# A change to a kernel

A Trainium2 kernel in Tile for eight cores. Each change is traced through the code before it is run; then its result is given, and at the end why.

## The inputs

From the reference program:

~~~python
D_MODEL = 1024
BATCH = 1
SEQ = 512
DEPTH = 1
CONV_GROUPS = 8
ATTN_HEADS = 8
HEAD_DIM = D_MODEL // (CONV_GROUPS + ATTN_HEADS)
CONV_WIDTH = CONV_GROUPS * HEAD_DIM
ATTN_WIDTH = ATTN_HEADS * HEAD_DIM
MIX_WIDTH = CONV_WIDTH + ATTN_WIDTH
IN_WIDTH = 3 * CONV_WIDTH + 3 * ATTN_WIDTH
CONV_K = 3
MOBA_BLOCK = 256
MOBA_TOPK = 3
ATTN_Q_CHUNK = 64
PEER_HEADS = 8
PEER_NKEYS = 128
PEER_N_EXPERTS = PEER_NKEYS * PEER_NKEYS
PEER_DKEY = 256
PEER_TOPK = 16
PEER_TOKEN_CHUNK = 128
NORM_EPS = 1e-6
NEG_INF = -1e30
kernel_name = "hybrid_conv_moba_peer_block"
_drawn_inputs = setup_float32
def setup_float32(seed: int = 0) -> dict:
    key = jax.random.key(0)
    ks = jax.random.split(key, 16)
    D = D_MODEL
    def nrm(k, shape, scale):
        return jax.random.normal(k, shape, jnp.float32) * scale
    return {
        "x": nrm(ks[0], (BATCH, SEQ, D), 1.0),
        "c": nrm(ks[1], (BATCH, D), 1.0),
        "ada_w": nrm(ks[2], (DEPTH, D, 6 * D), 0.5 * D ** -0.5),
        "ada_b": nrm(ks[3], (DEPTH, 6 * D), 0.02),
        "mix_pre_gain": 1.0 + nrm(ks[4], (DEPTH, D), 0.02),
        "mix_post_gain": 1.0 + nrm(ks[5], (DEPTH, D), 0.02),
        "w_in": nrm(ks[6], (DEPTH, D, IN_WIDTH), D ** -0.5),
        "conv_w": nrm(ks[7], (DEPTH, CONV_K, CONV_WIDTH), CONV_K ** -0.5),
        "group_gain": 1.0 + nrm(ks[8], (DEPTH, MIX_WIDTH), 0.02),
        "w_out": nrm(ks[9], (DEPTH, MIX_WIDTH, D), MIX_WIDTH ** -0.5),
        "ffn_pre_gain": 1.0 + nrm(ks[10], (DEPTH, D), 0.02),
        "ffn_post_gain": 1.0 + nrm(ks[11], (DEPTH, D), 0.02),
        "peer_wq": nrm(ks[12], (DEPTH, D, PEER_HEADS * PEER_DKEY), D ** -0.5),
        "peer_keys": nrm(ks[13], (DEPTH, PEER_HEADS, 2, PEER_NKEYS, PEER_DKEY // 2), (PEER_DKEY // 2) ** -0.5),
        "peer_u": nrm(ks[14], (DEPTH, PEER_N_EXPERTS, D), D ** -0.5),
        "peer_v": nrm(ks[15], (DEPTH, PEER_N_EXPERTS, D), D ** -0.5),
    }
def setup_float32(seed=0):
    import zlib
    import numpy as np
    out = dict(_drawn_inputs(seed))
    spreads = {}
    factors = {}
    for name, (base, spread) in spreads.items():
        noise = np.random.default_rng([zlib.crc32(name.encode()), seed]).standard_normal(out[name].shape)
        drawn = base * np.exp(spread * noise) if base else spread * noise
        out[name] = __import__('jax').numpy.asarray(drawn.astype(out[name].dtype))
    for name, factor in factors.items():
        out[name] = (out[name] * factor).astype(out[name].dtype)
    return out
def setup_inputs():
    return {k: jnp.asarray(v).astype(jnp.bfloat16) for k, v in setup_float32(0).items()}
~~~

## The kernel

This version passes the check below.

~~~python
import numpy as np
import ml_dtypes
from concourse import mybir
import concourse.bass as bass
FP = mybir.dt.float32
BF = mybir.dt.bfloat16
FR = mybir.dt.float32r
U32 = mybir.dt.uint32
AF = mybir.ActivationFunctionType
ALU = mybir.AluOpType
AX = mybir.AxisListType
GRP = [list(range(8))]
EPS = 1e-6
ALL = ("core_a", "core_b", "hbm")
def input_shard_spec():
    return {
        "x": (None, ALL, None),
        "peer_wq": (None, None, ALL),
        "peer_keys": (None, ALL, None, None, None),
        "peer_u": (None, ALL, None),
        "peer_v": (None, ALL, None),
    }
def _consts():
    p = np.arange(128)
    ident = np.eye(128)
    mask = np.where(p[None, :] <= p[:, None], 0.0, -1e30)
    blk = (p[:, None] // 64 == p[None, :] // 64).astype(np.float64)
    selb = np.zeros((128, 4, 64))
    for b in range(4):
        for m in range(64):
            j, bb = m // 4, m % 4
            if bb == b:
                selb[np.arange(8) * 16 + j, b, m] = 1.0
    same = (p[:, None] // 4 == p[None, :] // 4).astype(np.float64)
    return np.concatenate([ident, mask, blk, same, selb.reshape(128, 256)], axis=1).astype(ml_dtypes.bfloat16)
def kernel(tc, ins, outs):
    nc = tc.nc
    V, S, T, P, D = nc.vector, nc.scalar, nc.tensor, nc.gpsimd, nc.sync
    pid = nc.partition_id()
    PE, ACT, DVE = mybir.EngineType.PE, mybir.EngineType.Activation, mybir.EngineType.DVE
    def cc(stream, out, in_, **kw):
        with tc.collective(replica_groups=GRP, shared_outs=[out], sems=1, stream=stream) as c:
            (recv,) = c.sems
            inc = c.remote_dma_broadcast_einops(out, in_, remote_sem=recv, **kw)
            c.wait_inc(recv, inc, acquire=[out])
    def cc_many(stream, sends):
        with tc.collective(
            replica_groups=GRP, shared_outs=[o for o, _, _ in sends], sems=len(sends), stream=stream
        ) as c:
            inc = [
                c.remote_dma_broadcast_einops(o, i, remote_sem=r, **kw) for (o, i, kw), r in zip(sends, c.sems)
            ]
            for (o, _, _), r, n in zip(sends, c.sems, inc):
                c.wait_inc(r, n, acquire=[o])
    def gate(dma, on):
        tc.add_manual_dep(
            dma.ins, on.ins.name,
            mybir.DependencyInfo(mybir.DependencyClass.Sync, mybir.DependencyReason.DATA), reason="load order",
        )
    psp = tc.psum_pool(name="psum", bufs=6)
    ps = psp.__enter__()
    def bank(shape, dt=FP):
        return ps.tile(shape, dt, name="bank", tag="b")
    def ubank(shape, dt=FP):
        return ps.tile(shape, dt, name="ubank", tag="u", bufs=2)
    keepc = tc.sbuf_pool(name="keep", bufs=1)
    kp = keepc.__enter__()
    cst = kp.tile([128, 3 * 128 + 256], BF, name="cst")
    ident = kp.tile([128, 128], BF, name="ident")
    mask = cst[:, 0:128]
    selb = cst[:, 384:640].rearrange("p (b m) -> p b m", b=4)
    identf = kp.tile([128, 128], FP, name="identf")
    blk = cst[:, 128:256]
    ones = kp.tile([128, 128], BF, name="ones")
    samef = kp.tile([128, 128], FP, name="samef")
    io = kp.tile([128, 128, 16], BF, name="io")
    sel = kp.tile([128, 16], BF, name="sel")
    uv = [kp.tile([128, 2, 1024], BF, name=f"u{i}", tag=f"uv{i}") for i in range(8)]
    uT = kp.tile([128, 8, 2048], BF, name="uT", tag="uT")
    wqr = kp.tile([128, 8, 256], FR, name="wqr")
    kT = kp.tile([128, 2, 128], FR, name="kT")
    x1n = kp.tile([64, 4, 256], FP, name="x1n")
    gp2n = kp.tile([64, 256], FP, name="gp2n")
    x1 = kp.tile([128, 8, 64], FP, name="x1")
    h2b = [kp.tile([128, 4, 64], BF, name=f"h2b{h}") for h in range(2)]
    h2l = [kp.tile([128, 4, 64], BF, name=f"h2l{h}") for h in range(2)]
    h2bg = [kp.tile([128, 8, 4, 64], BF, name=f"h2bg{h}") for h in range(2)]
    h2lg = [kp.tile([128, 8, 4, 64], BF, name=f"h2lg{h}") for h in range(2)]
    gp2 = kp.tile([128, 8], FP, name="gp2")
    g2x = kp.tile([128, 2, 16, 4], FP, name="g2x")
    x1x = kp.tile([128, 2, 64, 4], FP, name="x1x")
    epsb = kp.tile([128, 1], FP, name="epsb")
    ctab = nc.inline_tensor(_consts(), name="ctab")
    mixc = tc.sbuf_pool(name="mix", bufs=1)
    mx = mixc.__enter__()
    ms = tc.manual_schedule(engines={PE, ACT, DVE, mybir.EngineType.SP, mybir.EngineType.Pool})
    ms.__enter__()
    vc = mx.tile([8, 128], BF, name="vc")
    va = mx.tile([56, 128], BF, name="va")
    vb = mx.tile([64, 128], BF, name="vb")
    rows = lambda ap: ap.rearrange("(a b) -> a b", b=128)
    xo = mx.tile([64, 1024], BF, name="xo")
    S.dma_start(out=vc[:], in_=rows(ins["c"][0]))
    S.dma_start(out=xo[:], in_=ins["x"][0])
    S.dma_start(out=ident[:], in_=ctab[:, 0:128])
    S.dma_start(out=va[0:8, :], in_=rows(ins["mix_pre_gain"][0]))
    S.dma_start(out=va[8:56, :], in_=rows(ins["ada_b"][0]))
    S.preload_act_table_set("natural_log_exp_and_others")
    V.memset(vb[:], 0.0)
    V.memset(epsb[:], EPS)
    V.memset(ones[:], 1.0)
    wadav = ins["ada_w"][0].rearrange("(k p) n -> p k n", p=128)
    wa = [mx.tile([128, 4, 256], BF, name=f"wa{h}") for h in range(2)]
    for h in range(2):
        D.dma_start(out=wa[h][:], in_=wadav[:, 4 * h : 4 * h + 4, bass.ds(pid * 256, 256)])
    wi = mx.tile([128, 8, 6, 64], BF, name="wi")
    winv = ins["w_in"][0].rearrange("(k p) (s r n) -> p k s r n", p=128, s=6, r=8)
    def wload(slot, sec):
        return D.dma_start(
            out=wi[:, :, slot, :], in_=winv[:, :, sec, bass.ds(pid, 1), :].rearrange("p k o n -> p k (o n)")
        )
    for slot, sec in ((1, 3), (3, 4), (0, 1), (2, 2)):
        wload(slot, sec)
    bulk = []
    def load(out, in_, on=None):
        d = D.dma_start(out=out, in_=in_)
        if len(bulk) > 2:
            gate(d, bulk[-3])
        if on is not None:
            gate(d, on)
        bulk.append(d)
    uview = ins["peer_u"][0].rearrange("(i p) d -> p i d", p=128)
    vview = ins["peer_v"][0].rearrange("(i p) d -> p i d", p=128)
    wb = mx.tile([128, 8, 512], BF, name="wb")
    wo = mx.tile([128, 8, 1024], BF, name="wo")
    wov = ins["w_out"][0].rearrange("(h r p) d -> h p r d", h=2, r=8)
    wq = mx.tile([128, 8, 256], BF, name="wq")
    keys = mx.tile([128, 2, 128], BF, name="keys")
    P.dma_start(out=vb[0:8, :], in_=rows(ins["mix_post_gain"][0]))
    P.dma_start(out=vb[8:16, :], in_=rows(ins["ffn_pre_gain"][0]))
    P.dma_start(out=vb[16:24, :], in_=rows(ins["ffn_post_gain"][0]))
    gg2 = ins["group_gain"][0].rearrange("(h r p) -> h r p", h=2, r=8)
    for h in range(2):
        P.dma_start(out=vb[24:32, h * 64 : (h + 1) * 64], in_=gg2[h])
    P.dma_start(out=vb[32:56, 0:64], in_=ins["conv_w"][0].rearrange("k (r p) -> (k r) p", r=8))
    P.iota(io[:], pattern=[[1, 128], [0, 16]], base=0, channel_multiplier=0, allow_small_or_imprecise_dtypes=True)
    P.tensor_copy(sel[:], ident[:, bass.ds(pid * 16, 16)])
    ups = {}
    def ut_t(i, bk):
        ups[i] = bk([128, 8, 128], BF)
        for k in range(8):
            T.transpose(ups[i][:, k, :], uv[i // 2][:, i % 2, k * 128 : (k + 1) * 128], ident[:])
    def ut_e(i, h, f):
        f(uT[:, h * 4 : h * 4 + 4, i * 128 : (i + 1) * 128], ups[i][:, h * 4 : h * 4 + 4, :])
    def ut(i, engs):
        ut_t(i, ubank)
        for h in range(2):
            ut_e(i, h, V.tensor_copy if engs[h] == "v" else S.copy)
    def warm(n, bk=ubank):
        wp = bk([128, 128])
        for _ in range(n):
            T.matmul(wp[:], ident[:], ident[:], start=True, stop=True)
    ss = mx.tile([64, 1], FP, name="ss")
    rs = mx.tile([64, 1], FP, name="rs")
    junk = mx.tile([64, 1024], BF, name="junk")
    xn = mx.tile([64, 1024], BF, name="xn")
    V.scalar_tensor_tensor(junk[:], xo[:], 1.0, xo[:], op0=ALU.mult, op1=ALU.mult, accum_out=ss[:])
    cps0 = ubank([128, 8], BF)
    T.transpose(cps0[:], vc[:], ident[0:8, 0:8])
    sg = mx.tile([128, 8], FP, name="sg")
    S.activation(sg[:], cps0[:], AF.Exp, scale=-1.0)
    S.activation(rs[:], ss[:], AF.Ln, scale=1.0 / 1024, bias=epsb[0:64])
    S.activation(rs[:], rs[:], AF.Exp, scale=-0.5)
    V.tensor_scalar_add(sg[:], sg[:], 1.0)
    V.reciprocal(sg[:], sg[:])
    V.tensor_mul(sg[:], cps0[:], sg[:])
    sc = mx.tile([128, 8, 2], BF, name="sc")
    V.tensor_copy(sc[:, :, 0], sg[:])
    V.tensor_sub(sc[:, :, 1], sg[:], sc[:, :, 0])
    V.tensor_scalar_mul(xn[:], xo[:], rs[:])
    def matvec(w, nb, name):
        mps = ubank([128, nb, 2])
        for i in range(nb):
            for k in range(8):
                T.matmul(mps[:, i, :], w(k)[:, i * 128 : (i + 1) * 128], sc[:, k, :], start=(k == 0), stop=(k == 7))
        mown = mx.tile([128, nb], FP, name=name)
        return mown, V.tensor_reduce(mown[:], mps[:], axis=AX.X, op=ALU.add)
    warm(19)
    m1o, m1i = matvec(lambda k: wa[k // 4][:, k % 4], 2, "m1o")
    xnT = [bank([128, 4, 64], BF) for _ in range(2)]
    for k in range(8):
        T.transpose(xnT[k // 4][:, k % 4, :], xn[:, k * 128 : (k + 1) * 128], ident[0:64, 0:64])
    xTo = [mx.tile([128, 4, 64], BF, name=f"xTo{h}") for h in range(2)]
    hT = [mx.tile([128, 8, 4, 64], BF, name=f"hT{h}") for h in range(2)]
    V.tensor_copy(xTo[0][:], xnT[0][:])
    S.copy(xTo[1][:], xnT[1][:])
    xop = bank([128, 8, 64], BF)
    for k in range(8):
        T.transpose(xop[:, k, :], xo[:, k * 128 : (k + 1) * 128], ident[0:64, 0:64])
    V.tensor_copy(identf[:], ident[:])
    mod1 = mx.tile([128, 16], FP, name="mod1")
    mod2 = mx.tile([128, 32], FP, name="mod2")
    cc_many(
        "m",
        [(mod1[:].rearrange("p (r i) -> p r i", r=8), m1o[:], dict(repeat="R p i -> S p R i"))]
        + [
            (
                hT[h][:].rearrange("p r k m -> p r (k m)"), xTo[h][:].rearrange("p k m -> p (k m)"),
                dict(repeat="R p f -> S p R f"),
            )
            for h in range(2)
        ],
    )
    vps = ubank([128, 56], BF)
    T.transpose(vps[:], va[:], ident[0:56, 0:56])
    vT = mx.tile([128, 56], FP, name="vT")
    V.tensor_copy(vT[:], vps[:])
    vps2 = ubank([128, 64], BF)
    T.transpose(vps2[:], vb[:], ident[0:64, 0:64])
    vT2 = mx.tile([128, 64], FP, name="vT2")
    ggo = mx.tile([128, 1], FP, name="ggo")
    dcw = mx.tile([64, 3, 64], FR, name="dcw")
    cwo = mx.tile([64, 3], FP, name="cwo")
    warm(18, bank)
    a1 = mx.tile([128, 8], FP, name="a1")
    shb = mx.tile([128, 8], BF, name="shb")
    bia = mx.tile([128, 3], FP, name="bia")
    bq = mx.tile([128, 1], FP, name="bq")
    wis = [mx.tile([128, 4, 64], BF, name=f"wis{k}") for k in range(8)]
    wit = [mx.tile([128, 2, 64], BF, name=f"wit{k}") for k in range(8)]
    V.tensor_add(mod1[:, 8:16], mod1[:, 8:16], vT[:, 16:24])
    a1i = V.scalar_tensor_tensor(a1[:], mod1[:, 8:16], 1.0, vT[:, 0:8], op0=ALU.add, op1=ALU.mult)
    V.tensor_add(shb[:], mod1[:, 0:8], vT[:, 8:16])
    bps = ubank([128, 3])
    def bias(m):
        for k in range(8):
            T.matmul(
                bps[:, m : m + 1], wi[:, k, 2 * m : 2 * m + 2, :].rearrange("p a n -> p (a n)"), shb[:, k : k + 1],
                start=(k == 0), stop=(k == 7),
            )
    for m in range(2):
        bias(m)
    for k in range(8):
        if k in (3, 6):
            S.activation(wis[k][:], wi[:, k, 0:4, :], AF.Copy, scale=a1[:, k : k + 1])
        else:
            V.tensor_scalar_mul(wis[k][:], wi[:, k, 0:4, :], a1[:, k : k + 1])
    V.tensor_copy(bia[:, 0:2], bps[:, 0:2])
    V.tensor_scalar_mul(bq[:], bia[:, 0:1], 0.125)
    v2i = V.tensor_copy(vT2[:], vps2[:])
    S.copy(x1[:], xop[:])
    for k in range(3):
        P.tensor_copy(cwo[:, k : k + 1], vT2[0:64, bass.ds(pid + 32 + k * 8, 1)])
    P.tensor_copy(ggo[:], vT2[:, bass.ds(pid + 24, 1)])
    pt = [bank([128, 512]) for _ in range(3)]
    def proj(m, k):
        return T.matmul(
            pt[m][:].rearrange("p (r n) -> p r n", r=8),
            (wis[k][:, 2 * m : 2 * m + 2] if m < 2 else wit[k][:]).rearrange("p a n -> p (a n)"), hT[k // 4][:, :, k % 4, :], start=(k == 0), stop=(k == 7),
        )
    for h in range(2):
        for m in (1, 0):
            for k in range(4 * h, 4 * h + 4):
                proj(m, k)
    for slot, sec in ((5, 5), (4, 0)):
        gate(wload(slot, sec), a1i)
    load(cst[:], ctab[:, 128:768], on=a1i)
    load(keys[:], ins["peer_keys"][0, 0].rearrange("s n k -> n s k"))
    load(wq[:], ins["peer_wq"][0].rearrange("(k p) n -> p k n", p=128))
    for h in range(2):
        load(wb[:, :, h * 256 : (h + 1) * 256], wadav[:, :, bass.ds(pid * 512 + (2048 + h * 256), 256)])
    for g in range(2):
        for h in range(2):
            load(wo[h * 64 : (h + 1) * 64, g * 4 : g * 4 + 4, :], wov[h, :, g * 4 : g * 4 + 4, :])
    qs = [mx.tile([128, 128 * (3 - 2 * h)], BF, name=f"qs{h}") for h in range(2)]
    gcs = mx.tile([64, 512], FP, name="gcs")
    gbs = mx.tile([64, 512], FP, name="gbs")
    ks = mx.tile([128, 512], BF, name="ks")
    vs = mx.tile([128, 4, 64], BF, name="vs")
    V.tensor_scalar_add(ks[64:128, :], pt[1][64:128, :], bia[64:128, 1:2])
    for k in range(8):
        (V if k < 5 else P).tensor_scalar(wit[k][:], wi[:, k, 4:6, :], a1[:, k : k + 1], None, op0=ALU.mult)
    S.activation(qs[1][64:128, :], pt[0][64:128, 384:512], AF.Identity, scale=0.125, bias=bq[64:128])
    S.activation(qs[0][64:128, :], pt[0][64:128, 0:384], AF.Identity, scale=0.125, bias=bq[64:128])
    S.activation(gcs[:], pt[0][0:64, :], AF.Identity, bias=bia[0:64, 0:1])
    for k in range(3):
        P.tensor_scalar(dcw[:, k, :], ident[0:64, 0:64], cwo[:, k : k + 1], None, op0=ALU.mult)
    P.tensor_copy(samef[:], cst[:, 256:384])
    e64 = mx.tile([128, 64], FP, name="e64")
    P.memset(e64[:], 64.0 * EPS)
    epsc = mx.tile([128, 1], FP, name="epsc")
    P.memset(epsc[:], 0.0)
    P.memset(epsc[0:64, :], EPS)
    dz = mx.tile([128, 4, 128], BF, name="dz")
    P.memset(dz[:], 0.0)
    P.tensor_copy(wqr[:], wq[:])
    sps_ = {}
    def smask(i):
        sps_[i] = (bank if i else ubank)([128, 512])
        T.matmul(sps_[i][:, i * 128 : (i + 1) * 128], ident[:], mask, start=True, stop=False)
    def score(i):
        n = (i + 1) * 128
        qi = qs[1][64:128, :] if i == 3 else qs[0][64:128, i * 128 : n]
        if i:
            T.matmul(sps_[i][:, 0 : i * 128], qi, ks[64:128, 0 : i * 128], start=False, stop=False)
        T.matmul(sps_[i][:, i * 128 : n], qi, ks[64:128, i * 128 : n], start=False, stop=True)
    for i in (3, 2, 1, 0):
        smask(i)
    for i in (3, 2, 1, 0):
        score(i)
    bias(2)
    for k in range(8):
        proj(2, k)
    vT_ = mx.tile([128, 512], BF, name="vT_")
    vp = ubank([128, 4, 64], BF)
    def vtr():
        for t in range(4):
            T.transpose(vp[:, t, :], vT_[64:128, t * 128 : (t + 1) * 128], ident[64:128, 64:128])
    u = mx.tile([64, 514], FR, name="uconv")
    V.memset(u[:, 0:2].bitcast(FP), 0.0)
    nbs, zs, pes, pts, yps = {}, {}, {}, {}, {}
    def smax(i):
        n = (i + 1) * 128
        nb = mx.tile([128, 1], FP, name=f"nb{i}")
        V.tensor_reduce(nb[:], sps_[i][:, 0:n], axis=AX.X, op=ALU.max, negate=True)
        nbs[i] = nb
    def sexp(i):
        n = (i + 1) * 128
        pe = mx.tile([128, 512], BF, name=f"pe{i}")
        z = mx.tile([128, 1], FP, name=f"z{i}")
        S.activation(pe[:, 0:n], sps_[i][:, 0:n], AF.Exp, bias=nbs[i][:], accum_out=z[:])
        zs[i] = z
        pes[i] = pe
    def sdz(i):
        P.tensor_scalar(dz[:, i, 64:128], e64[:], zs[i][:], zs[i][:], op0=ALU.mult, op1=ALU.mult)
    ptp = {}
    def spt(i):
        pp = bank([128, 512], BF)
        for b in range(i + 1):
            T.transpose(pp[:, b * 128 : (b + 1) * 128], pes[i][:, b * 128 : (b + 1) * 128], ident[:])
        ptp[i] = pp
    def sptc(i, eng):
        n = (i + 1) * 128
        pt_ = mx.tile([128, 512], BF, name=f"pts{i}")
        (S.copy if eng == "s" else V.tensor_copy)(pt_[:, 0:n], ptp[i][:, 0:n])
        pts[i] = pt_
    def spv(i):
        h, o = i // 2, i % 2 * 128
        if h not in yps:
            yps[h] = bank([128, 256])
        for b in range(i + 1):
            T.matmul(
                yps[h][64:128, o : o + 128], vs[:, b, :], pts[i][:, b * 128 : (b + 1) * 128], start=(b == 0), stop=(b == i)
            )
    sq = mx.tile([128, 512], BF, name="sq")
    rg = mx.tile([128, 512], FP, name="rgn")
    yn = mx.tile([128, 512], BF, name="yn")
    gps_ = {}
    def yconv(h):
        c = slice(h * 256, (h + 1) * 256)
        V.tensor_mul(yps[h][0:64, :], cps[0:64, c], gbs[:, c])
    def gnorm_a(h):
        S.activation(sq[:, h * 256 : (h + 1) * 256], yps[h][:], AF.Square)
    def gnorm_z(h):
        gp = bank([128, 256])
        for j in range(2):
            T.matmul(gp[:, j * 128 : (j + 1) * 128], dz[:, 2 * h + j, :], ident[:], start=j == 0, stop=False)
        gps_[h] = gp
    def gnorm_m(h):
        T.matmul(gps_[h][:], blk, sq[:, h * 256 : (h + 1) * 256], start=False, stop=True)
    def gnorm_r(h):
        c = slice(h * 256, (h + 1) * 256)
        S.activation(rg[:, c], gps_[h][:], AF.Ln, scale=1.0 / 64, bias=epsc[:])
        S.activation(rg[:, c], rg[:, c], AF.Exp, scale=-0.5)
    def gnorm_y(h):
        c = slice(h * 256, (h + 1) * 256)
        return V.scalar_tensor_tensor(yn[:, c], yps[h][:], ggo[:], rg[:, c], op0=ALU.mult, op1=ALU.mult)
    def conv():
        cps = bank([128, 512])
        for k in range(3):
            T.matmul(cps[0:64, :], dcw[:, k, :], u[:, k : k + 512], start=(k == 0), stop=(k == 2))
        return cps
    smax(3)
    sexp(3)
    smax(2)
    sexp(2)
    smax(1)
    smax(0)
    V.scalar_tensor_tensor(u[:, 2:514], pt[1][0:64, :], bia[0:64, 1:2], gcs[:], op0=ALU.add, op1=ALU.mult)
    V.tensor_copy(bia[:, 2:3], bps[:, 2:3])
    spt(3)
    sexp(1)
    spt(2)
    sptc(3, "v")
    S.activation(vT_[64:128, :], pt[2][64:128, :], AF.Identity, bias=bia[64:128, 2:3])
    spt(1)
    vtr()
    cps = conv()
    V.tensor_copy(vs[:], vp[:])
    sexp(0)
    sptc(2, "v")
    spt(0)
    sptc(1, "s")
    S.activation(gbs[:], pt[2][0:64, :], AF.Identity, bias=bia[0:64, 2:3])
    sptc(0, "s")
    for i in (3, 2, 1, 0):
        sdz(i)
    spv(3)
    spv(2)
    yconv(1)
    spv(1)
    spv(0)
    yconv(0)
    m2o, _ = matvec(lambda k: wb[:, k], 4, "m2o")
    gnorm_z(1)
    gnorm_z(0)
    gnorm_a(1)
    gnorm_m(1)
    gnorm_a(0)
    gnorm_r(1)
    gnorm_m(0)
    gnorm_y(1)
    gnorm_r(0)
    yni = gnorm_y(0)
    yr = mx.tile([128, 8, 64], BF, name="yr")
    cc_many(
        "y",
        [
            (mod2[:].rearrange("p (r i) -> p r i", r=8), m2o[:], dict(repeat="R p i -> S p R i")),
            (yr[:], yn[:], dict(rearrange="R p (S f) -> S p R f")),
        ],
    )
    for i in range(4):
        load(uv[i][:], uview[:, 2 * i : 2 * i + 2, :], on=yni if i == 0 else None)
    kps = ubank([128, 2, 128], BF)
    for s in range(2):
        T.transpose(kps[:, s, :], keys[:, s, :], ident[:])
    warm(46)
    V.tensor_copy(kT[:], kps[:])
    V.tensor_add(mod2[:], mod2[:], vT[:, 24:56])
    g1, sh2, sc2, g2 = (mod2[:, s * 8 : s * 8 + 8] for s in range(4))
    gp1 = mx.tile([128, 8], FP, name="gp1")
    V.tensor_mul(gp1[:], g1, vT2[:, 0:8])
    a2 = mx.tile([128, 8], FP, name="a2")
    V.scalar_tensor_tensor(a2[:], sc2, 1.0, vT2[:, 8:16], op0=ALU.add, op1=ALU.mult)
    V.tensor_mul(gp2[:], g2, vT2[:, 16:24])
    H = [slice(0, 4), slice(4, 8)]
    ops = [bank([128, 4, 64]) for _ in range(2)]
    s2 = [[mx.tile([128, 4, 64], BF, name=f"sqc{n}{h}") for h in range(2)] for n in range(2)]
    rr = [mx.tile([128, 64], FP, name=f"rc{n}") for n in range(2)]
    bc = lambda a, h: a[:, H[h]].unsqueeze(2).to_broadcast([128, 4, 64])
    rb = lambda r: r[:, None, :].to_broadcast([128, 4, 64])
    t1 = mx.tile([128, 8, 64], FP, name="t1")
    t2 = mx.tile([128, 8, 64], FP, name="t2")
    t3 = mx.tile([128, 8, 64], FP, name="t3")
    for h in range(2):
        for k in range(4):
            for r in range(8):
                kk = h * 4 + k
                T.matmul(ops[h][:, k, :], wo[:, r, kk * 128 : (kk + 1) * 128], yr[:, r, :], start=(r == 0), stop=(r == 7))
        S.activation(s2[0][h][:], ops[h][:], AF.Square)
        V.tensor_tensor(t1[:, H[h]], ops[h][:], bc(gp1, h), op=ALU.mult)
    sp1 = bank([128, 64])
    for k in range(8):
        T.matmul(sp1[:], ones[:], s2[0][k // 4][:, k % 4, :], start=(k == 0), stop=(k == 7))
    S.activation(rr[0][:], sp1[:], AF.Ln, scale=1.0 / 1024, bias=epsb[:])
    S.activation(rr[0][:], rr[0][:], AF.Exp, scale=-0.5)
    for i in range(3):
        ut_t(i, ubank if i < 2 else bank)
    ut_e(0, 0, S.copy)
    sp2 = bank([128, 64])
    for e, c in ((V, slice(0, 5)), (P, slice(5, 8))):
        e.tensor_tensor(
            t1[:, c], t1[:, c], rr[0][:, None, :].to_broadcast([128, c.stop - c.start, 64]), op=ALU.mult
        )
    for h in range(2):
        V.tensor_tensor(x1[:, H[h]], x1[:, H[h]], t1[:, H[h]], op=ALU.add)
        S.activation(s2[1][h][:], x1[:, H[h]], AF.Square)
        for k in range(4):
            T.matmul(sp2[:], ones[:], s2[1][h][:, k, :], start=(h == 0 and k == 0), stop=(h == 1 and k == 3))
    for h in range(2):
        V.tensor_tensor(t2[:, H[h]], x1[:, H[h]], bc(a2, h), op=ALU.mult)
    for h in range(2):
        ut_e(1, h, V.tensor_copy)
    S.activation(rr[1][:], sp2[:], AF.Ln, scale=1.0 / 1024, bias=epsb[:])
    S.activation(rr[1][:], rr[1][:], AF.Exp, scale=-0.5)
    for i in range(3, 8):
        ut_t(i, bank)
    ut_e(0, 1, S.copy)
    for i in range(2, 6):
        for h in range(2):
            ut_e(i, h, S.copy)
    for h in range(2):
        V.tensor_tensor(t2[:, H[h]], t2[:, H[h]], rb(rr[1]), op=ALU.mult)
        V.tensor_tensor(h2b[h][:], t2[:, H[h]], bc(sh2, h), op=ALU.add)
    for h in range(2):
        V.tensor_tensor(t3[:, H[h]], t2[:, H[h]], bc(sh2, h), op=ALU.add)
        V.tensor_tensor(h2l[h][:], t3[:, H[h]], h2b[h][:], op=ALU.subtract)
    for i in range(6, 8):
        for h in range(2):
            ut_e(i, h, V.tensor_copy)
    cc_many(
        "b",
        [
            (
                dst[h][:].rearrange("p r k m -> p r (k m)"), src[h][:].rearrange("p k m -> p (k m)"),
                dict(repeat="R p f -> S p R f"),
            )
            for dst, src in ((h2bg, h2b), (h2lg, h2l))
            for h in range(2)
        ],
    )
    mixc.__exit__(None, None, None)
    ffnc = tc.sbuf_pool(name="ffn", bufs=1, reuse_waits="tile")
    fx = ffnc.__enter__()
    vw = [kp.tile([128, 2, 1024], BF, name=f"vw{i}", tag=f"uv{i}") for i in range(8)]
    def vload(i, on=None):
        load(vw[i][:], vview[:, 2 * i : 2 * i + 2, :], on=on)
    ge = [fx.tile([128, n, 512], BF, name=f"ge{n}") for n in (12, 4)]
    abk = {}
    def amat_k(i, h):
        if h == 0:
            abk[i] = bank([128, 512])
        for k in range(4 * h, 4 * h + 4):
            T.matmul(
                abk[i][:].rearrange("p (r m) -> p r m", r=8), uT[:, k, i * 128 : (i + 1) * 128], h2bg[h][:, :, k % 4, :],
                start=(k == 0), stop=(k == 7),
            )
    def gelu(i):
        S.activation(ge[i // 12][:, i % 12, :], abk[i][:], AF.Gelu_apprx_tanh)
    def amat(i):
        amat_k(i, 0)
        amat_k(i, 1)
        gelu(i)
    h2p = [fx.tile([128, 512], FR, name=f"h2p{k}") for k in range(8)]
    qT = [fx.tile([128, 512], FR, name=f"qT{s}") for s in range(2)]
    def repack(k, eng):
        h = k // 4
        return eng.tensor_tensor(
            h2p[k][:].rearrange("p (r m) -> p r m", r=8), h2bg[h][:, :, k % 4, :], h2lg[h][:, :, k % 4, :], op=ALU.add
        )
    qps = []
    def qproj(k):
        if k == 0:
            qps.extend(bank([128, 512]) for _ in range(2))
        for s in range(2):
            T.matmul(qps[s][:], wqr[:, k, s * 128 : (s + 1) * 128], h2p[k][:], start=(k == 0), stop=(k == 6))
    def qevac():
        for s, f in ((0, S.copy), (1, V.tensor_copy)):
            f(
                qT[s][:].rearrange("p (q r j) -> p q r j", q=4, r=8),
                qps[s][:].rearrange("p (r q j) -> p q r j", r=8, q=4),
            )
    v1 = fx.tile([128, 4, 2, 16], FP, name="v1")
    i16 = fx.tile([128, 4, 2, 16], U32, name="i16")
    cand = fx.tile([128, 4, 80], FP, name="cand")
    t16 = fx.tile([128, 4, 16], FP, name="t16")
    p16 = fx.tile([128, 4, 16], U32, name="p16")
    spb = {}
    def scores(q):
        spb[q] = bank([128, 256])
        for s in range(2):
            T.matmul(
                spb[q][:, s * 128 : (s + 1) * 128], qT[s][:, q * 128 : (q + 1) * 128], kT[:, s, :], start=True, stop=True
            )
    def topk(h):
        tmp = fx.tile([128, 4, 128], FP, name="tmp")
        tmc = fx.tile([128, 2, 80], FP, name="tmc")
        sides = [(2 * h + j, s, spb[2 * h + j][:, s * 128 : (s + 1) * 128]) for j in range(2) for s in range(2)]
        for j in range(2):
            for n, (q, s, src) in list(enumerate(sides))[2 * j : 2 * j + 2]:
                V.max(v1[:, q, s, 0:8], src)
            for n, (q, s, src) in list(enumerate(sides))[2 * j : 2 * j + 2]:
                V.match_replace(tmp[:, n], v1[:, q, s, 0:8], src, -3e38)
            for n, (q, s, src) in list(enumerate(sides))[2 * j : 2 * j + 2]:
                V.max(v1[:, q, s, 8:16], tmp[:, n])
            for n, (q, s, src) in list(enumerate(sides))[2 * j : 2 * j + 2]:
                V.max_index(i16[:, q, s, 0:8], v1[:, q, s, 0:8], src)
                V.max_index(i16[:, q, s, 8:16], v1[:, q, s, 8:16], tmp[:, n])
        qq = (2 * h, 2 * h + 1)
        for q in qq:
            a, b = v1[:, q, 0, :], v1[:, q, 1, :]
            V.tensor_tensor(
                cand[:, q, 0:64].rearrange("p (i j) -> p i j", i=8),
                a[:, 0:8].unsqueeze(2).to_broadcast([128, 8, 8]), b[:, None, 0:8].to_broadcast([128, 8, 8]), op=ALU.add,
            )
            V.tensor_scalar_add(cand[:, q, 64:72], b[:, 8:16], a[:, 0:1])
            V.tensor_scalar_add(cand[:, q, 72:80], a[:, 8:16], b[:, 0:1])
        for q in qq:
            V.max(t16[:, q, 0:8], cand[:, q, :])
        for q in qq:
            V.match_replace(tmc[:, q % 2], t16[:, q, 0:8], cand[:, q, :], -3e38)
        for q in qq:
            V.max(t16[:, q, 8:16], tmc[:, q % 2])
        for q in qq:
            V.max_index(p16[:, q, 0:8], t16[:, q, 0:8], cand[:, q, :])
            V.max_index(p16[:, q, 8:16], t16[:, q, 8:16], tmc[:, q % 2])
    rT = [fx.tile([128, 2, 3, 16], BF, name=f"rT{h}") for h in range(2)]
    def lookup(h):
        qq = slice(2 * h, 2 * h + 2)
        sm = lambda name, dt=FP: fx.tile([128, 2, 16], dt, name=name, bufs=2)
        te, rt = sm("te"), fx.tile([128, 3, 2, 16], BF, name="rt", bufs=2)
        zz = fx.tile([128, 2], FP, name="zz", bufs=2)
        V.tensor_tensor(te[:], t16[:, qq], t16[:, qq, 0:1].to_broadcast([128, 2, 16]), op=ALU.subtract)
        th, tr_ = sm("th"), sm("tr")
        S.activation(th[:], te[:], AF.Tanh, scale=0.5)
        hi, lo, hf, lf, m9, m8 = sm("hi", U32), sm("lo", U32), sm("hf"), sm("lf"), sm("m9"), sm("m8")
        V.tensor_single_scalar(hi[:], p16[:, qq], 3, op=ALU.logical_shift_right)
        V.tensor_single_scalar(lo[:], p16[:, qq], 7, op=ALU.bitwise_and)
        V.tensor_copy(hf[:], hi[:])
        V.tensor_copy(lf[:], lo[:])
        ij = fx.tile([128, 2, 2, 16], BF, name="ij", bufs=2)
        ib = fx.tile([128, 2, 2, 16], BF, name="ib", bufs=2)
        V.tensor_single_scalar(m9[:], hf[:], 9.0, op=ALU.is_equal)
        V.tensor_scalar(m8[:], hf[:], 8.0, 8.0, op0=ALU.is_equal, op1=ALU.mult)
        V.scalar_tensor_tensor(ij[:, 1], hf[:], 9.0, lf[:], op0=ALU.is_lt, op1=ALU.mult)
        V.scalar_tensor_tensor(m9[:], lf[:], 8.0, m9[:], op0=ALU.add, op1=ALU.mult)
        V.scalar_tensor_tensor(hf[:], hf[:], 8.0, hf[:], op0=ALU.is_lt, op1=ALU.mult)
        V.tensor_tensor(ij[:, 1], ij[:, 1], m8[:], op=ALU.add)
        V.tensor_copy(ib[:].rearrange("p s q k -> p q s k"), i16[:, qq])
        V.tensor_tensor(ij[:, 0], hf[:], m9[:], op=ALU.add)
        eq = fx.tile([128, 4, 16, 16], BF, name="eq")
        f4 = lambda t_: t_[:].rearrange("p s q k -> p (s q) k")
        V.tensor_tensor(
            eq[:], io[:, None, 0:16, :].to_broadcast([128, 4, 16, 16]),
            f4(ij).unsqueeze(2).to_broadcast([128, 4, 16, 16]), op=ALU.is_equal,
        )
        V.tensor_tensor(eq[:], eq[:], f4(ib).unsqueeze(3).to_broadcast([128, 4, 16, 16]), op=ALU.mult)
        with nc.allow_low_precision(reason="small integers, one nonzero term"):
            V.tensor_reduce(
                rt[:, 0:2].rearrange("p f q k -> p (f q) k"), eq[:].rearrange("p a m k -> p a k m"), axis=AX.X, op=ALU.add
            )
        V.tensor_scalar(tr_[:], th[:], -1.0, 1.0, op0=ALU.mult, op1=ALU.add)
        V.reciprocal(tr_[:], tr_[:])
        V.scalar_tensor_tensor(te[:], th[:], 1.0, tr_[:], op0=ALU.add, op1=ALU.mult)
        V.tensor_reduce(zz[:], te[:], axis=AX.X, op=ALU.add)
        V.reciprocal(zz[:], zz[:])
        V.tensor_tensor(rt[:, 2], te[:], zz[:].unsqueeze(2).to_broadcast([128, 2, 16]), op=ALU.mult)
        rg8 = fx.tile([128, 8, 96], BF, name=f"rg8{h}")
        send = (rg8[:], rt[:].rearrange("p f q k -> p (f q k)"), dict(repeat="R p f -> S p R f"))
        return rg8, send
    rgps = {}
    def unpack_a(h, rg8):
        rgps[h] = fx.tile([128, 6, 8, 16], BF, name="rgp", bufs=2)
        S.copy(rgps[h][:].rearrange("p a r k -> p r a k"), rg8[:].rearrange("p r (a k) -> p r a k", a=6))
    def unpack_b(h):
        rps = ubank([128, 6, 16])
        for a in range(6):
            T.matmul(rps[:, a, :], rgps[h][:, a].rearrange("p r k -> p (r k)"), sel[:], start=True, stop=True)
        S.copy(rT[h][:].rearrange("p q f j -> p f q j"), rps[:].rearrange("p (f q) j -> p f q j", q=2))
    ohs, gos, grs, ws, yrs, tail = {}, {}, {}, {}, {}, []
    def onehot(q):
        oh = fx.tile([128, 2, 128, 16], BF, name="oh", bufs=2)
        ohs[q] = oh
        brd = lambda f: rT[q // 2][:, q % 2, f, :][:, None, :].to_broadcast([128, 128, 16])
        V.tensor_tensor(oh[:, 0], io[:], brd(0), op=ALU.is_equal)
        V.tensor_tensor(oh[:, 0], oh[:, 0], brd(2), op=ALU.mult)
        V.tensor_tensor(oh[:, 1], io[:], brd(1), op=ALU.is_equal)
    def gpart(q, j4, sends=()):
        if j4 == 0:
            gos[q] = fx.tile([128, 128, 16], BF, name="go", bufs=2)
        gps = ubank([128, 4, 128])
        for jj in range(4):
            j = j4 * 4 + jj
            T.matmul(gps[:, jj, :], ohs[q][:, 1, :, j], ohs[q][:, 0, :, j], start=True, stop=True)
        S.copy(gos[q][:, :, j4 * 4 : j4 * 4 + 4].rearrange("p i j -> p j i"), gps[:])
        if j4 == 3:
            gr = fx.tile([128, 8, 256], BF, name="gr", bufs=2)
            gsend = (gr[:], gos[q][:].rearrange("p (s i) j -> p s (i j)", s=8), dict(rearrange="R p S f -> S p R f"))
            cc_many("g", [*sends, gsend])
            grs[q] = gr
    def wmul(q, h):
        if h == 0:
            ws[q] = [fx.tile([128, n * 8, 16], BF, name=f"ws{n}", bufs=2) for n in (12, 4)]
        i0, n = (0, 12) if h == 0 else (12, 4)
        V.tensor_tensor(
            ws[q][h][:].rearrange("p (i r) j -> p i r j", r=8),
            ge[h][:].rearrange("p i (r m) -> p i r m", r=8)[:, :, :, q * 16 : (q + 1) * 16],
            grs[q][:].rearrange("p r (i j) -> p i r j", i=16)[:, i0 : i0 + n], op=ALU.mult,
        )
    def ymat(q, extra=()):
        extra = list(extra)
        W = [w[:].rearrange("p (i r) j -> p i (r j)", r=8) for w in ws[q]]
        ysd = tail[0][:, 0, q, :]
        for h in range(2):
            for c0, n in ((512, 256), (768, 256)) if q == 3 and h == 1 else ((h * 512, 512),):
                yp = bank([128, 512])
                for i in range(16):
                    T.matmul(
                        yp[:, 0:n], W[i // 12][:, i % 12], vw[i // 2][:, i % 2, c0 : c0 + n],
                        start=(i == 0), stop=(i == 15),
                    )
                    if i % 4 == 3 and extra:
                        extra.pop(0)()
                S.copy(ysd[:, c0 : c0 + n], yp[:, 0:n])
            if q == 3:
                c = slice(h * 512, (h + 1) * 512)
                cc("so"[h], tail[0][:, 1, q, c], ysd[:, c], rearrange="R (S j) f -> S (R j) f")
        yrs[q] = tail[0][:, 1, q, :]
        if q < 3:
            cc("s", yrs[q], ysd, rearrange="R (S j) f -> S (R j) f")
    outv = outs[0][0].rearrange("(r q j) (b n) -> q (j b) r n", r=8, q=4, b=4)
    fqs = {}
    def store_a(q):
        fps = bank([64, 256])
        for b in range(4):
            fi = T.matmul(
                fps[:], selb[:, b, :], yrs[q][:, b * 256 : (b + 1) * 256], start=(b == 0), stop=(b == 3)
            )
        fq = fx.tile([64, 256], FP, name="fq", bufs=2)
        f2 = fx.tile([64, 1], FP, name="f2", bufs=2)
        S.activation(fq[:], fps[:], AF.Square, accum_out=f2[:])
        fqs[q] = (fps, fq, f2)
        return fi
    def og(q):
        return tail[0][0:64, 2:4].rearrange("p a q n -> p (a q n)")[:, q * 2048 : (q + 1) * 2048].rearrange(
            "p (r n) -> p r n", r=8
        )
    def store_b(q):
        fps, fq, f2 = fqs[q]
        tps_ = bank([64, 1])
        T.matmul(tps_[:], samef[0:64, 0:64], f2[:], start=True, stop=True)
        r = fx.tile([64, 1], FP, name="fr", bufs=2)
        S.activation(r[:], tps_[:], AF.Ln, scale=1.0 / 1024, bias=epsb[0:64])
        S.activation(r[:], r[:], AF.Exp, scale=-0.5)
        V.scalar_tensor_tensor(fq[:], fps[:], r[:], gp2n[:], op0=ALU.mult, op1=ALU.mult)
        oq = fx.tile([64, 256], BF, name="oq", bufs=2)
        V.tensor_tensor(oq[:], fq[:], x1n[:, q, :], op=ALU.add)
        cc("o", og(q), oq[:], repeat="R p n -> S p R n")
    def out(q):
        return D.dma_start(out=outv[q], in_=og(q))
    S.preload_act_table_set("gelu_apprx_tanh_and_others")
    vg = repack(0, V)
    for k, e in ((2, P), (1, V), (3, P)):
        repack(k, e)
    for k, e in ((4, V), (7, P), (5, V), (6, V)):
        repack(k, e)
    for i in range(4, 8):
        load(uv[i][:], uview[:, 2 * i : 2 * i + 2, :], on=vg if i == 4 else None)
    for i in range(8):
        vload(i)
    P.tensor_copy(
        g2x[:].rearrange("p e j b -> p j b e"),
        gp2[:].rearrange("p (b e) -> p b e", e=2)[:, None].to_broadcast([128, 16, 4, 2]),
    )
    for e in range(2):
        P.tensor_copy(x1x[:, e], x1[:].rearrange("p (b e) m -> p e m b", e=2)[:, e])
    G = lambda q, j4: (lambda: gpart(q, j4))
    for i in range(3):
        amat_k(i, 0)
    amat_k(0, 1)
    gelu(0)
    for k in (0, 1, 2, 3, 4, 5, 7, 6):
        qproj(k)
    qevac()
    amat_k(1, 1)
    gelu(1)
    scores(0)
    amat_k(2, 1)
    gelu(2)
    scores(1)
    topk(0)
    amat(3)
    scores(2)
    scores(3)
    ut(8, "ss")
    amat(4)
    ut(9, "ss")
    rg0, r0 = lookup(0)
    cc_many("r", [r0])
    topk(1)
    amat(5)
    ut(10, "ss")
    amat(6)
    ut(11, "ss")
    amat(7)
    unpack_a(0, rg0)
    amat(8)
    unpack_b(0)
    onehot(0)
    ut(12, "ss")
    amat(9)
    ut(13, "ss")
    amat(10)
    ut(14, "ss")
    gpart(0, 0)
    rg1, r1 = lookup(1)
    amat_k(11, 0)
    gpart(0, 1)
    amat_k(11, 1)
    gelu(11)
    ut(15, "ss")
    gpart(0, 2)
    amat_k(12, 0)
    gpart(0, 3, [r1])
    amat_k(12, 1)
    gelu(12)
    onehot(1)
    amat(13)
    unpack_a(1, rg1)
    amat_k(14, 0)
    amat_k(14, 1)
    gelu(14)
    unpack_b(1)
    gpart(1, 0)
    amat_k(15, 0)
    gpart(1, 1)
    amat_k(15, 1)
    gelu(15)
    gpart(1, 2)
    wmul(0, 0)
    gpart(1, 3)
    onehot(2)
    S.preload_act_table_set("natural_log_exp_and_others")
    wmul(0, 1)
    tail.append(kp.tile([128, 4, 4, 1024], BF, name="tail", tag="uT"))
    fp_ = bank([64, 2, 128])
    for e in range(2):
        T.transpose(fp_[:, e, :], g2x[:, e].rearrange("p j b -> p (j b)"), identf[:])
    S.copy(gp2n[:].rearrange("p (e n) -> p e n", e=2), fp_[:])
    for h in range(2):
        xp = bank([64, 2, 2, 128])
        for qq in range(2):
            for e in range(2):
                T.transpose(
                    xp[:, qq, e], x1x[:, e, (2 * h + qq) * 16 : (2 * h + qq + 1) * 16].rearrange("p j b -> p (j b)"),
                    identf[:],
                )
        S.copy(x1n[:, 2 * h : 2 * h + 2].rearrange("p q (e n) -> p q e n", e=2), xp[:])
    onehot(3)
    for h in range(2):
        wmul(1, h)
    nop = lambda: None
    SA = lambda q: (lambda: store_a(q))
    SB = lambda q: (lambda: (store_b(q), out(q) if q < 2 else None))
    ymat(0, [nop, G(2, 0), G(2, 1), G(2, 2), G(2, 3)])
    for h in range(2):
        wmul(2, h)
    ymat(1, [nop, G(3, 0), G(3, 1), G(3, 2), G(3, 3), SA(0), SB(0)])
    for h in range(2):
        wmul(3, h)
    ymat(2, [nop, nop, nop, SA(1), SB(1)])
    ymat(3, [nop, nop, nop, SA(2), SB(2)])
    fi = store_a(3)
    gate(out(2), fi)
    store_b(3)
    out(3)
    ms.__exit__(None, None, None)
    ffnc.__exit__(None, None, None)
    keepc.__exit__(None, None, None)
    psp.__exit__(None, None, None)
~~~

## The check

Each version is built for the chip and then run in the instruction-level simulator with its race detector on. The run must end, and the outputs must be finite and agree with the reference within bounds. A version can fail by a data race, a semaphore race, a deadlock, NaN or inf, wrong values, a read of memory that it has not written, or a refusal by the build. The simulator fills memory that was never written with NaN and refuses most reads of bytes that still belong to an earlier tile. Tile gives a tile its slot at its first write; tiles of one tag take their slots in the order in which the code first writes them, while other ready work may be reordered; a deadlock over slots is found when the kernel is built.

## Change 1, to the kernel above

~~~diff
--- before.py
+++ after.py
@@ -194,9 +194,6 @@
     hT = [mx.tile([128, 8, 4, 64], BF, name=f"hT{h}") for h in range(2)]
     V.tensor_copy(xTo[0][:], xnT[0][:])
     S.copy(xTo[1][:], xnT[1][:])
-    xop = bank([128, 8, 64], BF)
-    for k in range(8):
-        T.transpose(xop[:, k, :], xo[:, k * 128 : (k + 1) * 128], ident[0:64, 0:64])
     V.tensor_copy(identf[:], ident[:])
     mod1 = mx.tile([128, 16], FP, name="mod1")
     mod2 = mx.tile([128, 32], FP, name="mod2")
@@ -215,13 +212,13 @@
     T.transpose(vps[:], va[:], ident[0:56, 0:56])
     vT = mx.tile([128, 56], FP, name="vT")
     V.tensor_copy(vT[:], vps[:])
+    warm(24, bank)
     vps2 = ubank([128, 64], BF)
     T.transpose(vps2[:], vb[:], ident[0:64, 0:64])
     vT2 = mx.tile([128, 64], FP, name="vT2")
     ggo = mx.tile([128, 1], FP, name="ggo")
     dcw = mx.tile([64, 3, 64], FR, name="dcw")
     cwo = mx.tile([64, 3], FP, name="cwo")
-    warm(18, bank)
     a1 = mx.tile([128, 8], FP, name="a1")
     shb = mx.tile([128, 8], BF, name="shb")
     bia = mx.tile([128, 3], FP, name="bia")
@@ -248,7 +245,6 @@
     V.tensor_copy(bia[:, 0:2], bps[:, 0:2])
     V.tensor_scalar_mul(bq[:], bia[:, 0:1], 0.125)
     v2i = V.tensor_copy(vT2[:], vps2[:])
-    S.copy(x1[:], xop[:])
     for k in range(3):
         P.tensor_copy(cwo[:, k : k + 1], vT2[0:64, bass.ds(pid + 32 + k * 8, 1)])
     P.tensor_copy(ggo[:], vT2[:, bass.ds(pid + 24, 1)])
@@ -304,6 +300,9 @@
         if i:
             T.matmul(sps_[i][:, 0 : i * 128], qi, ks[64:128, 0 : i * 128], start=False, stop=False)
         T.matmul(sps_[i][:, i * 128 : n], qi, ks[64:128, i * 128 : n], start=False, stop=True)
+    xop = ubank([128, 8, 64], BF)
+    for k in range(8):
+        T.transpose(xop[:, k, :], xo[:, k * 128 : (k + 1) * 128], ident[0:64, 0:64])
     for i in (3, 2, 1, 0):
         smask(i)
     for i in (3, 2, 1, 0):
@@ -401,6 +400,7 @@
     sptc(2, "v")
     spt(0)
     sptc(1, "s")
+    S.copy(x1[:], xop[:])
     S.activation(gbs[:], pt[2][0:64, :], AF.Identity, bias=bia[0:64, 2:3])
     sptc(0, "s")
     for i in (3, 2, 1, 0):
~~~

### Trace

1. Hunks in order.
 - Hunk 1 removes `xop = bank([128, 8, 64], BF)` (tag "b", 6 slots) and its eight transposes.
 - Hunk 2 moves the warm-up ahead of `vps2` and makes it `warm(24, bank)`.
 - Hunk 3 removes `S.copy(x1[:], xop[:])` from after `v2i`.
 - Hunk 4 creates `xop = ubank([128, 8, 64], BF)` (tag "u", `bufs=2`) with its transposes just before the `smask` loop.
 - Hunk 5 puts `S.copy(x1[:], xop[:])` between `sptc(1, "s")` and the `gbs` activation.

2. Hunk 1: size and legality. `xop` is 8·64·2 = 1024 bytes per partition, which fits one 2 KiB bank. The input is `xo` [64, 1024], the identity is 64x64, and the output is BF for BF input. In the new place `xo` and `ident` are unchanged since their loads, so the operands hold.

3. Hunk 2: the warm tile. `wp` in tag "b" is written by 24 matmuls with `start=True, stop=True` and never read, so it is released after the last one. Before it come `xnT[0]` and `xnT[1]`, giving three tiles of six. Later come `pt[1]`, `pt[0]`, `sps_[3]`, `sps_[2]`, `sps_[1]`, `pt[2]`: six slots, with the `xnT` tiles and `wp` already free. Tag "b" has room.

4. Hunk 2: `vps2` in tag "u". Earlier "u" tiles are `cps0`, the `wp` of `warm(19)`, `mps` of m1 and `vps`. When `vps2` is written, `mps` frees by the `tensor_reduce` that precedes it on Vector, and `vps` by `V.tensor_copy(vT[:], vps[:])`. Nothing here waits on later PE work.

5. Hunk 3: who needs `x1` early? The next readers are `V.tensor_tensor(x1[:, H[h]], x1[:, H[h]], t1[:, H[h]], op=ALU.add)`, well after `yni`. The later copy still precedes them, so no unwritten read comes from the move.

6. Hunk 4: the "u" slots by first write. After `vps2` comes `bps`, written by `bias(0)` and `bias(1)`. `vps2` ends at `v2i`. Call bps's slot A, vps2's slot B. Then `xop` is written first by the transposes; slot A is still held, because `bias(2)` writes it and `V.tensor_copy(bia[:, 2:3], bps[:, 2:3])` reads it later. So `xop` takes B once `v2i` is done.

7. Next in the loop `for i in (3, 2, 1, 0): smask(i)`: trips 3, 2, 1 take `bank`. Trip 0 evaluates `(bank if i else ubank)([128, 512])`, a third "u" tile, while `bps` and `xop` are both held. Which can be released before `smask(0)` writes?

8. Slot A: its last accesses are `bias(2)` on PE, placed after all `score(i)` calls, and the Vector copy of `bps[:, 2:3]`. `bias(2)` stands behind `smask(0)` on PE. The code runs under `tc.manual_schedule(engines={PE, ACT, DVE, ...})`, which names PE, so its written order is taken as fixed. A cannot come free first.

9. Slot B: the only reader of `xop` is `S.copy(x1[:], xop[:])`, now after `sptc(1, "s")` on ACT. That `sptc` reads `ptp[1]`, which `spt(1)` writes by PE transposes, behind `smask(0)` on PE. ACT is in the same manual set; ahead of the copy also stands `sexp(0)`, which reads `sps_[0]` itself. So B waits for `smask(0)` as well.

10. Does the earlier code avoid this by count? There `xop` sat in tag "b", and "u" ran `vps2`, `bps`, `sps_[0]`: `sps_[0]` took B after `v2i`. Two slots sufficed, and `vp` later took A after the `bps` copy. The new tile adds the third simultaneous occupant. The old place of the copy, before the projections, would also have let B go, but hunk 3 removed it.

11. Could ACT hoist the ready copy? Its data is ready after the transposes, and unordered work may move. The manual set lists ACT, and the whole body is written in that explicit order. The internals of `manual_schedule` are not printed; its name and engine list support fixed order.

12. Hunk 5: the copy reads PSUM and writes fp32 SBUF on ScalarE, shapes [128, 8, 64] both. The Trainium skill's "PSUM — Partial Sum Buffer" allows ScalarE any dtype on a PSUM read, so the instruction is legal.

13. Weighing. The cycle is `smask(0)` waits for a "u" slot; `xop` waits for the ACT copy, which waits for `sexp(0)` and `spt(1)`, both behind `smask(0)`; `bps` waits for `bias(2)`, also behind it. It depends on no timing. No race or value fault can be reached before it. The forecast is a slot deadlock found at build; the remaining doubt is whether ACT order is truly held.

Verdict before the run: it deadlocks (chance of passing: 4 in 100).

### Result

The version deadlocked.

~~~text
concourse.bass_interp.DeadlockException: Deadlock detected!
Tile ubank_429 (needed by I-430, InstMatmult from kernel.py::296) is waiting for a slot of tag 'u' of pool 'psum' (bufs=2); all of that tag's slots are held by ubank_322, ubank_414.
If the tiles on a line above must be live at the same time, raise bufs= for their tag or give some of them another tag.
Core 0, ins I-431, InstMatmult from kernel.py::301 deadlocked waiting for instruction I-430, InstMatmult from kernel.py::296 to start in instruction I-431
Core 0, ins I-432, InstMatmult from kernel.py::302 deadlocked waiting for instruction I-431, InstMatmult from kernel.py::301 to start in instruction I-432
Core 0, ins I-433, InstMatmult from kernel.py::301 deadlocked waiting for instruction I-432, InstMatmult from kernel.py::302 to start in instruction I-433
Core 0, ins I-434, InstMatmult from kernel.py::302 deadlocked waiting for instruction I-433, InstMatmult from kernel.py::301 to start in instruction I-434
Core 0, ins I-435, InstMatmult from kernel.py::301 deadlocked waiting for instruction I-434, InstMatmult from kernel.py::302 to start in instruction I-435
Core 0, ins I-437, InstMatmult from kernel.py::302 deadlocked waiting for instruction I-436, InstMatmult from kernel.py::302 to start in instruction I-437
Core 0, ins I-437, InstMatmult from kernel.py::302 deadlocked waiting for instruction I-430, InstMatmult from kernel.py::296 to start in instruction I-437
Core 0, ins I-438, InstMatmult from kernel.py::234 deadlocked waiting for instruction I-437, InstMatmult from kernel.py::302 to start in instruction I-438
Core 0, ins I-439, InstMatmult from kernel.py::234 deadlocked waiting for instruction I-438, InstMatmult from kernels/tile_own_5
~~~

## Trying a fix

Steps 6 to 9 found it: I-430 (line 296) is `smask(0)`, needing `ubank_429`, that is `sps_[0]`, while `ubank_322` (`bps`) and `ubank_414` (`xop`) hold both "u" slots. The message is cut. The repair moves the `x1` copy ahead of `smask`, freeing `xop` without that matmul.

~~~diff
--- before.py
+++ after.py
@@ -304,4 +304,5 @@
     for k in range(8):
         T.transpose(xop[:, k, :], xo[:, k * 128 : (k + 1) * 128], ident[0:64, 0:64])
+    S.copy(x1[:], xop[:])
     for i in (3, 2, 1, 0):
         smask(i)
@@ -401,5 +402,4 @@
     spt(0)
     sptc(1, "s")
-    S.copy(x1[:], xop[:])
     S.activation(gbs[:], pt[2][0:64, :], AF.Identity, bias=bia[0:64, 2:3])
     sptc(0, "s")
~~~

The copy now stands behind the `qs` and `gcs` activations, which need only `pt[0]` and biases already produced, so `xop` ends before `smask(0)` needs its slot. `bps` keeps the other slot until its last copy, and `vp` then takes it as before. Tag "b" has one tile fewer than in the passing version. `x1` is still written before `t1` is added. The moved warm-up adds no slot wait on later work, so little risk remains. Chance of passing: 95 in 100.

The patched version passed the check.

The run confirms that the patch cures the fault, though the patched version was not run on a chip. `xop` stays in tag "u" with its late transposes. Given up is the late place of the `x1` copy: `smask(0)` on TensorE now waits for that ScalarE copy, behind `qs` and `gcs`. A `V.tensor_copy` at the same place would free the slot too, by the code; no run tested it.

## Why change 1 failed

A tile that needs a slot must not stand, in the written order of engines in `manual_schedule`, ahead of work on which the last use of every holder depends. The rule comes from the code, and the message confirms the slot count. Before the change `xop` lay in tag "b", so `bps` and `sps_[0]` alone shared the two "u" slots at this point.

On a chip. The build stops while the instructions are being ordered, so no program exists and nothing reaches a chip.

The trace in hindsight. The forecast was right. Steps 6 to 9 decided it. The "three tiles of six" of step 3 counts `xnT[0]`, `xnT[1]` and `wp`, and stands. One sentence of step 10 is false as written: with `xop` created just before the `smask` loop, the old place of the copy comes before the tile is written, so leaving the copy there could not have let slot B go. It has to follow the transposes and stand ahead of the ScalarE work that needs `smask(0)`, which is where the patched version puts it. The forecast did not rest on that sentence. The result settles the doubt of step 11: ScalarE did not hoist the ready copy ahead of `sexp(0)`. That step rested on a guess about the unprinted `manual_schedule`.

To carry over. When a tile moves to another tag under a manual schedule, count the tiles of that tag that are live at its first write and at the first write of each later tile of the tag. Where they hold every slot, check that the last use of at least one holder does not depend, through any fixed-order engine, on work behind the write that needs the slot. In the patched version `bps` still ends behind `smask(0)`, and `xop` alone frees the slot.
